# A change to a kernel

A Trainium2 kernel in Tile for eight cores. Each change is traced through the code before it is run; then its result is given, and at the end why.

## The inputs

From the reference program:

~~~python
D_MODEL = 2048
BATCH = 1
SEQ = 1024
DEPTH = 1
HEAD_DIM = 64
N_HEADS_DIL = 12
DIL_PATTERNS = ((128, 1), (512, 4), (2048, 16))
DIL_BLOCK = 128
N_HEADS_GLA = 4
GLA_DK = 128
GLA_DV = 256
GLA_GATE_RANK = 16
GLA_TAU = 16.0
GLA_CHUNK = 64
N_HEADS_MEM = 4
MEM_LEN = 256
REL_BUCKETS = 32
REL_MAX_DIST = 2048
EPS = 1e-6
NEG_INF = -1e30
D_DIL = N_HEADS_DIL * HEAD_DIM
D_GLA_K = N_HEADS_GLA * GLA_DK
D_GLA_V = N_HEADS_GLA * GLA_DV
D_MEM = N_HEADS_MEM * HEAD_DIM
D_MIX = D_DIL + D_GLA_V + D_MEM
IN_SIZES = (D_DIL, D_DIL, D_DIL,
            D_GLA_K, D_GLA_K, D_GLA_V,
            GLA_GATE_RANK,
            D_MEM,
            D_MIX)
D_IN_PROJ = sum(IN_SIZES)
IN_SPLIT_IDX = tuple(int(i) for i in np.cumsum(IN_SIZES)[:-1])
kernel_name = "hybrid_dilated_gla_memory_block"
_drawn_inputs = setup_float32
def setup_float32(seed: int = 0) -> dict:
    key = jax.random.key(0)
    ks = jax.random.split(key, 12)
    nrm = lambda k, shape, s: jax.random.normal(k, shape, jnp.float32) * s
    return {
        "x": nrm(ks[0], (BATCH, SEQ, D_MODEL), 1.0),
        "mem": nrm(ks[1], (BATCH, MEM_LEN, D_MODEL), 1.0),
        "norm_pre_w": 1.0 + nrm(ks[2], (DEPTH, D_MODEL), 0.02),
        "w_in": nrm(ks[3], (DEPTH, D_MODEL, D_IN_PROJ), D_MODEL ** -0.5),
        "rel_bias": nrm(ks[4], (REL_BUCKETS, N_HEADS_DIL), 0.1),
        "w_gla_gate2": nrm(ks[5], (DEPTH, GLA_GATE_RANK, D_GLA_K), GLA_GATE_RANK ** -0.5),
        "b_gla_gate": nrm(ks[6], (DEPTH, D_GLA_K), 0.1),
        "gla_norm_w": 1.0 + nrm(ks[7], (DEPTH, GLA_DV), 0.02),
        "mem_norm_w": 1.0 + nrm(ks[8], (DEPTH, D_MODEL), 0.02),
        "w_mem_kv": nrm(ks[9], (DEPTH, D_MODEL, 2 * D_MEM), D_MODEL ** -0.5),
        "w_out": nrm(ks[10], (DEPTH, D_MIX, D_MODEL), D_MIX ** -0.5),
        "norm_post_w": 1.0 + nrm(ks[11], (DEPTH, D_MODEL), 0.02),
    }
def setup_float32(seed=0):
    import zlib
    import numpy as np
    out = dict(_drawn_inputs(seed))
    spreads = {}
    factors = {'rel_bias': 6.885, 'gla_norm_w': 4.005, 'mem_norm_w': 8.0, 'norm_post_w': 4.111}
    for name, (base, spread) in spreads.items():
        noise = np.random.default_rng([zlib.crc32(name.encode()), seed]).standard_normal(out[name].shape)
        drawn = base * np.exp(spread * noise) if base else spread * noise
        out[name] = __import__('jax').numpy.asarray(drawn.astype(out[name].dtype))
    for name, factor in factors.items():
        out[name] = (out[name] * factor).astype(out[name].dtype)
    return out
def setup_inputs():
    return {k: jnp.asarray(v).astype(jnp.bfloat16) for k, v in setup_float32(0).items()}
~~~

## The kernel

This version passes the check below. Parts that the changes do not touch are left out, as marked.

~~~python
import itertools
import math
import ml_dtypes
import numpy as np
from concourse import bass, mybir
from concourse.libnrt import (
    TRN2_NUM_CORES_PER_NODE,
    PhysicalAddress,
    get_dma_mask_from_physical,
    logical_to_physical_core_id,
)
from concourse.kernels.custom_comms.operand import DstId, remote_transfer
BF16 = mybir.dt.bfloat16
F32 = mybir.dt.float32
AF = mybir.ActivationFunctionType
ALU = mybir.AluOpType
AX = mybir.AxisListType
POOL = mybir.EngineType.Pool
EPS = 1e-6
NEG = -1e30
NH = 3
def input_shard_spec():
    grp = ("core_a", "core_b")
    return {
        "x": (None, "hbm", None),
        "mem": (None, "hbm", None),
        "rel_bias": (None, grp),
        "w_gla_gate2": (None, None, grp),
        "b_gla_gate": (None, grp),
    }
def bucket(dist):
    n = np.maximum(dist, 1).astype(np.float32)
    large = 16 + (
        np.log(n / np.float32(16)) / np.float32(math.log(2048 / 16)) * np.float32(16)
    ).astype(np.int32)
    large = np.minimum(large, 31)
    return np.where(dist < 16, dist, large)
# ... lines 38 to 55 left out
def phys_of(node):
    return [
        logical_to_physical_core_id(lg, node, trn_type="TRN2")
        for lg in range(TRN2_NUM_CORES_PER_NODE)
    ]
def transfer(arm, rank, mask, sem, src, dst):
    lg = arm.logical - arm.logical % 8 + rank
    base = arm.pa.phys - arm.pa.phys % TRN2_NUM_CORES_PER_NODE
# ... lines 64 to 72 left out
        src=src,
        dst=dst,
    )
def legal_mask(arm, rank):
    lg = arm.logical - arm.logical % 8 + rank
    phys = logical_to_physical_core_id(lg % TRN2_NUM_CORES_PER_NODE, arm.node_id_4 & 1, trn_type="TRN2")
    return get_dma_mask_from_physical(arm.pa.phys % TRN2_NUM_CORES_PER_NODE, phys)
def spread(arm, ranks):
    masks, taken = {}, 0
    for k in sorted(ranks, key=lambda k: bin(legal_mask(arm, k)).count("1")):
        free = legal_mask(arm, k) & ~taken
        per = 8 if bin(legal_mask(arm, k)).count("1") == 16 else 4
        mine = [e for e in range(16) if free >> e & 1][:per]
        assert len(mine) == per
        masks[k] = sum(1 << e for e in mine)
        taken |= masks[k]
    return masks
class Plan:
    def __init__(self, banks):
        self.steps, self.banks, self.ahead = {}, banks, 0.0
    def add(self, name, eng, cost, fn, needs=(), bank=None, frees=None, idle=False):
        assert name not in self.steps
        for n in needs:
            assert n in self.steps, (name, n)
        self.steps[name] = dict(name=name, eng=eng, cost=cost, fn=fn, needs=list(needs), bank=bank, frees=frees, idle=idle, ahead=self.ahead)
# ... lines 98 to 137 left out
def kernel(tc, ins, outs):
    nc = tc.nc
    out = outs[0]
    V, S, T, G = nc.vector, nc.scalar, nc.tensor, nc.gpsimd
# ... lines 142 to 165 left out
    ):
        def acc(name, shape=(128, 512), dt=F32):
            return accp.tile(list(shape), dt, name=name, tag="acc")
        turn = itertools.count()
        def tmp(shape, dt, name, bank=None):
            return tmpp.tile(shape, dt, name=name, tag=f"tmp{next(turn) % 5 if bank is None else bank}")
        vpre = sb.tile([16, 128], BF16, name="vpre", tag="th", bufs=2)
# ... lines 173 to 175 left out
        ident = sb.tile([128, 128], BF16, name="ident")
        vecs = sb.tile([35, 128], BF16, name="vecs")
# ... lines 178 to 182 left out
        rb = sb.tile([32, 3], BF16, name="rb")
        gd(out=rb[:], in_=ins["rel_bias"][:, :])
        tab = sb.tile([35, 768], BF16, name="tab", tag="rden0")
        gd(out=tab[:], in_=tab_d[:, :])
        W = w_in[0].rearrange("(k q) c -> q k c", q=128)
        WM = w_mem[0].rearrange("(k q) c -> q k c", q=128)
        Wk = sb.tile([128, 16, 320], BF16, name="Wk", tag="A0")
        Wq = sb.tile([128, 16, 320], BF16, name="Wq", tag="A1")
        Wv = sb.tile([128, 16, 512], BF16, name="Wv", tag="w16")
        Wqk = sb.tile([128, 16, 256], BF16, name="Wqk", tag="Wqk")
        Wg = sb.tile([128, 16, 576], BF16, name="Wg")
        Wm = sb.tile([128, 16, 128], BF16, name="Wm", tag="row", bufs=5)
        xr = [sb.tile([128, 2048], BF16, name=f"xr{t}", tag="row", bufs=5) for t in range(4)]
        def load_v(k0):
            ks = slice(k0, k0 + 8)
            d(out=Wv[:, ks, 0:256], in_=W[:, ks, ds(3328 + 256 * p, 256)])
            d(out=Wv[:, ks, 256:512], in_=W[:, ks, ds(1536 + 192 * p, 256)])
        def load_x(t):
            w = 1024 if t == 0 else 2048
            for c0 in range(0, 2048, w):
                d(out=xr[t][:, c0 : c0 + w], in_=x[0, 128 * t : 128 * t + 128, c0 : c0 + w])
# ... lines 204 to 214 left out
        eps = sb.tile([128, 1], F32, name="eps")
        V.memset(eps[:], EPS)
        onesm = sb.tile([128, 512], BF16, name="onesm")
        G.memset(onesm[:], 1.0)
        reset = sb.tile([128, 512], BF16, name="reset")
        G.memset(reset[:], 1.0)
        G.memset(reset[:, 0:512:64], 0.0)
        vrow = sb.tile([128, 4, 384], BF16, name="vrow")
        vph = sb.tile([128, 4, 384], BF16, name="vph")
        G.memset(vrow[:], 1.0)
        G.memset(vph[:], 1.0)
        mvx = sb.tile([128, 2, 128], BF16, name="mvx")
        G.memset(mvx[:], 1.0)
        nvec = sb.tile([128, 35], F32, name="nvec")
        nwb = sb.tile([128, 16], BF16, name="nwb")
        mwb = sb.tile([128, 16], BF16, name="mwb")
        npre = sb.tile([128, 16], F32, name="npre")
        bg = nvec[:, 34:35]
        def columns():
            vp = tmp([128, 35], BF16, "vp")
            T.transpose(vp[:], vecs[:], ident[0:35, 0:35])
            V.tensor_copy(out=nvec[:], in_=vp[:])
            V.tensor_copy(out=mwb[:], in_=nvec[:, 16:32])
        def pre_columns():
            vp = tmp([128, 16], BF16, "vpp")
            T.transpose(vp[:], vpre[:], ident[0:16, 0:16])
            V.tensor_copy(out=npre[:], in_=vp[:])
            V.tensor_copy(out=nwb[:], in_=vp[:])
        rbx = sb.tile([35, 3, 32], BF16, name="rbx")
        G.memset(rbx[:], 1.0)
        bsrc = sb.tile([96, 2, 384], F32, name="bsrc", tag="st")
        bias1 = sb.tile([128, 3, 256], F32, name="bias1")
        bias23 = sb.tile([128, 3, 256], F32, name="bias23")
        def bias_tiles():
# ... lines 249 to 257 left out
            bd = nc.dram_tensor("bias_scratch", [96, pitch], F32, kind="Internal")
# ... lines 259 to 264 left out
        cst = sb.tile([128, 640], BF16, name="cst")
# ... lines 266 to 268 left out
        rt = sb.tile([128, 2], F32, name="rt")
        d(out=rt[:], in_=rt_d[ds(pid, 1), :, :].rearrange("o q c -> (o q) c"))
        g2w = sb.tile([16, 128], BF16, name="g2w")
        gd(out=g2w[:], in_=ins["w_gla_gate2"][0])
        mr = sb.tile([128, 2048], BF16, name="mr", tag="row", bufs=5)
# ... lines 274 to 278 left out
        def stats_tiles(tag):
            ss = sb.tile([128, 4], F32, name=f"ss_{tag}")
            ja = sb.tile([128, 1024], BF16, name=f"ja_{tag}", tag="PT", bufs=2)
            jv = sb.tile([128, 1024], BF16, name=f"jv_{tag}", tag="PT", bufs=2)
            rstds[tag] = sb.tile([128, 2], F32, name=f"rstd_{tag}")
            return ss, ja, jv, rstds[tag]
        def square_v(jv, row, ss, c, lo, hi):
            V.tensor_tensor_reduce(
                out=jv[:, 0 : hi - lo], in0=row[:, lo:hi], in1=row[:, lo:hi], scale=1.0, scalar=0.0,
                op0=ALU.mult, op1=ALU.add, accum_out=ss[:, c : c + 1],
            )
        def square_s(ja, row, ss, c, lo, hi):
            S.activation(out=ja[:, 0 : hi - lo], in_=row[:, lo:hi], func=AF.Square, accum_out=ss[:, c : c + 1])
        def rsqrt(rstd, ss):
            S.activation(out=rstd[:, 1:2], in_=ss[:, 0:1], func=AF.Ln, scale=1.0 / 2048, bias=rstd[:, 0:1])
            S.activation(out=rstd[:, 1:2], in_=rstd[:, 1:2], func=AF.Exp, scale=-0.5)
        def rest_of(rstd, ss):
            V.tensor_scalar(out=rstd[:, 0:1], in0=ss[:, 1:2], scalar1=1.0 / 2048, scalar2=EPS, op0=ALU.mult, op1=ALU.add)
        def stats(row, tag):
            ss, ja, jv, rstd = stats_tiles(tag)
            square_s(ja, row, ss, 0, 0, 1024)
            square_v(jv, row, ss, 1, 1024, 2048)
            rest_of(rstd, ss)
            rsqrt(rstd, ss)
        def stats_first(row, tag):
            ss, ja, jv, rstd = stats_tiles(tag)
            for h0 in (0, 1024):
                square_s(ja[:, h0 // 2 : h0 // 2 + 512], row, ss, h0 // 512, h0, h0 + 512)
                square_v(jv[:, h0 // 2 : h0 // 2 + 512], row, ss, h0 // 512 + 1, h0 + 512, h0 + 1024)
            V.tensor_reduce(out=ss[:, 0:1], in_=ss[:], axis=AX.X, op=ALU.add)
            S.activation(out=rstd[:, 1:2], in_=ss[:, 0:1], func=AF.Ln, scale=1.0 / 2048, bias=eps[:])
            S.activation(out=rstd[:, 1:2], in_=rstd[:, 1:2], func=AF.Exp, scale=-0.5)
        def scale(row, tag):
            rstd = rstds[tag]
            for c0 in (0, 1024):
                V.tensor_scalar(
                    out=row[:, c0 : c0 + 1024], in0=row[:, c0 : c0 + 1024], scalar1=rstd[:, 1:2], scalar2=None, op0=ALU.mult
                )
        xT = sb.tile([128, 16, 512], BF16, name="xT")
# ... lines 318 to 331 left out
        def xrest(t):
            for i in range(8):
                S.activation(
                    out=xT[:, 8 + i, 128 * t : 128 * t + 128], in_=xps[t][:, i, :], func=AF.Copy, scale=npre[:, 8 + i : 9 + i]
                )
        gv = sb.tile([128, 4, 256], BF16, name="gv")
        kglr = sb.tile([128, 512], BF16, name="kglr")
        k12 = sb.tile([128, 512], BF16, name="k12")
        qz = [sb.tile([128, 512], BF16, name=f"qz{h}") for h in range(4)]
        qb = [sb.tile([128, 512], BF16, name=f"qb{h}") for h in range(3)]
        HP = (slice(64, 128), slice(0, 64), slice(64, 128), slice(0, 64))
        NHP = (slice(0, 64), slice(64, 128), slice(0, 64), slice(64, 128))
# ... lines 344 to 347 left out
        krz = sb.tile([128, 2, 4, 128], BF16, name="krz")
        G.memset(krz[64:128, 0], 0.0)
        G.memset(krz[0:64, 1], 0.0)
        rk12 = sb.tile([128, 512], BF16, name="rk12")
        rk0 = sb.tile([128, 512], BF16, name="rk0")
        rvph = sb.tile([128, 4, 384], BF16, name="rvph")
        rvl = sb.tile([128, 384], BF16, name="rvl")
        rst = sb.tile([128, 256], BF16, name="rst")
        mkvs, rmkv = (sb.tile([128, 128], BF16, name=n) for n in ("mkvs", "rmkv"))
        def mm(o, l, r, k):
            T.matmul(o, l, r, start=(k == 0), stop=(k == 15))
        def full(W_, c0, name):
            ps = acc(name)
            for k in range(16):
                mm(ps[:], W_[:, k, c0 : c0 + 128], xT[:, k, :], k)
            return ps
        jobs, due = [], []
        def job(W_, c0, name, done):
            ps = []
            def step(k):
                if k == 0:
                    ps.append(acc(name))
                mm(ps[0][:], W_[:, k, c0 : c0 + 128], xT[:, k, :], k)
                if k == 15:
                    done(ps[0])
            jobs.extend((step, k) for k in range(16))
        def later(n, fn):
            due.append([n, fn])
        def tick():
            for e in due:
                e[0] -= 1
            for e in [e for e in due if e[0] <= 0]:
                due.remove(e)
                e[1]()
        def fill(n):
            for _ in range(n):
                if jobs:
                    step, k = jobs.pop(0)
                    step(k)
                tick()
        def ph(ap, c):
            return ap[:, c:512:4]
        mg = sb.tile([128, 2, 512], BF16, name="mg")
        md = sb.tile([128, 2, 512], BF16, name="md")
        on = [sb.tile([128, 512], BF16, name=f"on{i}") for i in range(2)]
        vbs = {}
        def vpart(t, k0, k1, c0=0, c1=448):
            if t not in vbs:
                vbs[t] = acc(f"v{t}")
            for k in range(k0, k1):
                T.matmul(
                    vbs[t][:, c0:c1], xT[:, k, 128 * t : 128 * t + 128], Wv[:, k, c0:c1],
                    start=(k == 0 and c0 == 0), stop=(k == 15 and c1 == 448), skip_group_check=True,
                )
        def vout(t):
            vb = vbs[t]
            V.tensor_copy(out=vrow[:, t, 64:192], in_=vb[:, 256:384])
            V.tensor_copy(out=vrow[:, t, 320:384], in_=vb[:, 384:448])
            last = S.copy(out=gv[:, t, :], in_=vb[:, 0:256])
            d(out=vph[32 * t : 32 * t + 32, :, 64:192], in_=vrow[:, t, 64:192])
            d(out=vph[32 * t : 32 * t + 32, :, 320:384], in_=vrow[:, t, 320:384])
            return last
        states = sb.tile([128, 8, 256], BF16, name="states")
# ... lines 411 to 417 left out
        def pair_send(sem, items):
            for arm in tc.SwitchCoreId([POOL], n=128):
                mate = (arm.logical % 8) ^ 1
                cc.remote_dma_fused([transfer(arm, mate, m, cc.sems[sem], a, b) for m, a, b in items])
            cc.wait_inc(cc.sems[sem], 16, acquire=[b for _, _, b in items])
        ENG = {mybir.EngineType.PE, mybir.EngineType.DVE, mybir.EngineType.Activation, mybir.EngineType.Pool}
        order = tc.manual_schedule(engines=ENG)
        order.__enter__()
        warm = sb.tile([128, 512], BF16, name="warm", tag="th", bufs=2)
        V.memset(warm[:], 0.5)
        wp = tmp([128, 512], F32, "wp")
        def warm_up(n):
            for _ in range(n):
                T.matmul(wp[:], warm[:, 0:128], warm[:], start=True, stop=True)
# ... lines 432 to 472 left out
        wo = sb.tile([128, 16, 512], BF16, name="wo", tag="w16")
        memT = sb.tile([128, 16, 128], BF16, name="memT", tag="row", bufs=5)
        def gf(name):
            return sb.tile([128, 512], F32, name=name, tag="gf", bufs=4)
        def keys0(ps):
            S.copy(out=kglr[:], in_=ps[:])
        def keys12(ps):
            nonlocal key_copy
            key_copy = V.tensor_copy(out=k12[:], in_=ps[:])
            pair_send(0, [(0x00FF, k12[:], rk12[:]), (0xFF00, kglr[:], rk0[:])])
        key_copy = None
        kt, qt, qf = (sb.tile([128, 512], BF16, name=n) for n in ("kt", "qt", "qf"))
# ... lines 485 to 491 left out
        def held(after=None, **kw):
            ld = d(**kw)
            tc.add_manual_dep(
                ld.ins, (after or key_copy).ins.name,
                mybir.DependencyInfo(mybir.DependencyClass.Sync, mybir.DependencyReason.DATA),
                reason="keys first",
            )
# ... lines 499 to 503 left out
        def mem_rows(g):
            pt = tmp([128, 8, 128], BF16, f"mtp{g}")
            for i in range(8):
                k = 8 * g + i
                T.transpose(pt[:, i, :], mr[:, 128 * k : 128 * k + 128], ident[:])
            V.tensor_tensor(
                out=memT[:, 8 * g : 8 * g + 8, :], in0=pt[:], in1=mwb[:, 8 * g : 8 * g + 8].unsqueeze(2).to_broadcast([128, 8, 128]), op=ALU.mult
            )
# ... lines 512 to 516 left out
        S.activation(out=az[:], in_=zp[:], func=AF.Abs, bias=bg)
        V.tensor_scalar(out=la[:], in0=zp[:], scalar1=bg, scalar2=0.0, op0=ALU.add, op1=ALU.min)
        fill(3)
        S.activation(out=az[:], in_=az[:], func=AF.Exp, scale=-1.0)
        S.activation(out=az[:], in_=az[:], func=AF.Ln, bias=1.0)
# ... lines 522 to 531 left out
        wpost = sb.tile([128, 512], BF16, name="wpost")
        held(out=wpost[:], in_=ins["norm_post_w"][0:1, ds(512 * p, 512)].to_broadcast([128, 512]))
        V.tensor_tensor_scan(out=cf[:], data0=onesm[:], data1=la[:], initial=0.0, op0=ALU.mult, op1=ALU.add)
        eb, enb, ef = (sb.tile([128, 512], BF16, name=n) for n in ("eb", "enb", "ef"))
        dec = sb.tile([128, 8], F32, name="dec")
        S.activation(out=enb[:], in_=cb[:], func=AF.Exp, scale=-1.0 / 16)
        S.activation(out=eb[:], in_=cb[:], func=AF.Exp, scale=1.0 / 16)
        S.activation(out=dec[:], in_=cb[:, 63:512:64], func=AF.Exp, scale=1.0 / 16)
        S.activation(out=ef[:], in_=cf[:], func=AF.Exp, scale=1.0 / 16)
        bias1m = sb.tile([128, 3, 256], F32, name="bias1m")
# ... lines 542 to 553 left out
        xres = sb.tile([128, 4, 512], BF16, name="xres", tag="row", bufs=5)
# ... lines 555 to 558 left out
        def bank_tile(name, shape, dt, fn):
            def go_(bank):
                t_[name] = tmp(shape, dt, name, bank)
                fn(t_[name])
            return go_
        fills, evacs = [], []
        def project(name, W_, c0, evac, cols=None, shared=False):
            w = cols or slice(0, 512)
            n = w.stop - w.start
            for k in range(0, 16, 512 // n):
                def step(k=k):
                    if k == 0 and not shared:
                        t_[name] = acc(name, (128, n))
                    for i in range(k, k + 512 // n):
                        mm(t_[name][:], W_[:, i, c0 : c0 + 128], xT[:, i, w], i)
# ... lines 574 to 580 left out
        def q_evac(h, bank, prev):
            add(f"qz{h}", "ACT", 0.48, lambda: S.activation(out=qz[h][HP[h], :], in_=t_[bank][HP[h], :], func=AF.Copy, scale=0.125), prev)
            if h < 3:
                add(f"qb{h}", "DVE", 0.35, lambda: V.tensor_copy(
                    out=qb[h][HP[h], :].rearrange("q (b c j) -> q b j c", b=4, c=4),
                    in_=qz[h][HP[h], :].rearrange("q (b j c) -> q b j c", b=4, c=4),
                ), [f"qz{h}"])
        def ev_t2(last):
            q_evac(0, "t2", [last])
            q_evac(3, "t2", [last])
            evacs.append(["qz0", "qz3"])
        def ev_gq(last):
            add("qt", "DVE", 0.6, lambda: V.scalar_tensor_tensor(out=qt[:], in0=t_["gq"][:], scalar=dks, in1=eb[:], op0=ALU.mult, op1=ALU.mult), [last])
            add("qf", "DVE", 0.6, lambda: V.scalar_tensor_tensor(out=qf[:], in0=t_["gq"][:], scalar=dks, in1=ef[:], op0=ALU.mult, op1=ALU.mult), [last])
            evacs.append(["qt", "qf"])
        def ev_t0(last):
            q_evac(1, "t0", [last])
            q_evac(2, "t0", [last])
            evacs.append(["qz1", "qz2"])
        def ev_gk(last):
            add("kt", "DVE", 0.6, lambda: V.tensor_tensor(out=kt[:], in0=t_["gk"][:], in1=enb[:], op=ALU.mult), [last])
            evacs.append(["kt"])
        for q in range(4):
            def mkv_(q=q):
                for k in range(4 * q, 4 * q + 4):
                    mm(t_["mkv"][:], Wm[:, k, :], memT[:, k, :], k)
# ... lines 607 to 613 left out
        def mvp_(t):
            T.transpose(t[:, 0, :], mkvs[64:128, :], ident[64:128, 64:128])
            T.transpose(t[:, 1, :], rmkv[64:128, :], ident[64:128, 64:128])
# ... lines 617 to 620 left out
        def kr_(t):
            for i in range(4):
                T.transpose(t[:, 128 * i : 128 * i + 128], kt[:, 128 * i : 128 * i + 128], ident[:])
# ... lines 624 to 627 left out
        for n in range(8):
            t, hf = divmod(n, 2)
            if hf == 0:
                def up_(u, t=t):
                    for i in range(2):
                        T.matmul(u[:, i, :], krz[:, i, t, :], gv[:, t, :], start=True, stop=True, skip_group_check=True)
                add(f"u{t}", "PE", 0.27, bank_tile(f"u{t}", [128, 2, 256], F32, up_), ["kz0", "kz1"], bank=f"u{t}")
            def tn_(n=n, t=t, hf=hf):
                tn = tns[n] = sb.tile([128, 256], F32, name=f"tn{n}", tag=f"tn{n % 3}")
                u = t_[f"u{t}"][:, hf, :]
                if n == 0:
                    V.tensor_copy(out=tn[:], in_=u)
                else:
                    V.scalar_tensor_tensor(out=tn[:], in0=tns[n - 1][:], scalar=dec[:, n - 1 : n], in1=u, op0=ALU.mult, op1=ALU.add)
            add(f"tn{n}", "DVE", 0.4, tn_, [f"u{t}"] + ([f"tn{n - 1}"] if n else []) + ([f"st{n - 3}"] if n > 2 else []), frees=f"u{t}" if hf else None)
            add(f"st{n}", "ACT", 0.4, lambda n=n: S.activation(out=states[:, n, :], in_=tns[n][:], func=AF.Copy, scale=dec[:, n : n + 1]), [f"tn{n}"])
        def send_states():
            pair_send(2, [(0xFFFF, states[:, 7, :], rst[:])])
            e1.__exit__(None, None, None)
        add("sends", "POOL", 0.3, send_states, ["st7", "sendm"])
        rr = sb.tile([128, 2, 3, 2, 512], BF16, name="rr", tag="st")
        rd, rg = rr[:, 0], rr[:, 1]
        ssr = sb.tile([128, 2, 4, 2], F32, name="ssr")
        e2 = sent = None
        def enter():
            nonlocal e2, cc, sent
            e2 = tc.collective(replica_groups=[list(range(8))], shared_outs=[rr[:], ssr[:, 0, 1:4], x21[:], x31[:]], sems=11, alternate_barrier_sems=True)
            cc = e2.__enter__()
            sent = cc.sems[8]
        def near(arm, rank):
            lm = legal_mask(arm, rank)
            me = arm.logical % 8
            return [e for e in range(16) if lm >> e & 1][(8 * (me // 2 % 2) if bin(lm).count("1") == 16 else 0):][:8]
        def put(sem, pairs, acquire, count, senders=range(8), last=False, wait=True, split=(8,)):
            for arm in tc.SwitchCoreId([POOL], n=512):
                me = arm.logical % 8
                pp_, r = divmod(me, 2)
                if me == 0:
                    if wait:
                        cc.wait_inc(cc.sems[sem], count, acquire=acquire)
                    continue
                if me not in senders:
                    continue
                taken = near(arm, 0)
                masks = [sum(1 << e for e in taken[sum(split[:k]) : sum(split[: k + 1])]) for k in range(len(pairs))]
                cc.remote_dma_fused([
                    transfer(arm, 0, m, cc.sems[sem], src, dst(pp_, r)) for m, (src, dst) in zip(masks, pairs)
                ], local_sem=sent)
                cc.wait_inc(sent, sum(split), acquire_for_writing=[src for src, _ in pairs], block_collective=last)
        fin3 = [sb.tile([128, 4, 512], BF16, name=f"fin3{r}", tag="row", bufs=5) for r in range(2)]
        x21, x31 = (sb.tile([128, 4, 512], BF16, name=f"x{t}1", tag="row", bufs=5) for t in (2, 3))
        sm2, sm3 = (sb.tile([128, 2, 4, 3], F32, name=f"sm{t}") for t in (2, 3))
# ... lines 680 to 682 left out
        for i, z in enumerate((*fin3, sm3, sm2), 2):
            add(f"zero{i}", "POOL", 1.9, lambda z=z: G.memset(z[:], 0.0), ["enter"])
        add("sendx", "POOL", 0.6, lambda: put(
            10, [(xres[:, 2, :], lambda q, r: x21[:, q, :]), (xres[:, 3, :], lambda q, r: x31[:, q, :])],
            [x21[:], x31[:]], 32, senders=(1, 3, 5, 7), split=(4, 4),
        ), ["enter"])
        add("rst", "WIRE", 2.3, lambda: None, ["sends"])
        rstm = sb.tile([128, 256], BF16, name="rstm")
        add("rstm", "DVE", 0.2, lambda: V.tensor_scalar(out=rstm[:], in0=rst[:], scalar1=rt[:, 0:1], scalar2=None, op0=ALU.mult), ["rst"])
        def quad_send(sem, src, dst, acquire):
            for arm in tc.SwitchCoreId([POOL], n=512):
                me = arm.logical % 8
                peers = {j: 2 * ((me // 2) ^ j) + me % 2 for j in (1, 2, 3)}
                masks = spread(arm, peers.values())
                cc.remote_dma_fused([
                    transfer(arm, k, masks[k], cc.sems[sem], src, dst(j)) for j, k in peers.items()
                ], local_sem=sent)
                cc.wait_inc(sent, sum(bin(m).count("1") for m in masks.values()), acquire_for_writing=[src])
            cc.wait_inc(cc.sems[sem], 16, acquire=acquire)
        project("t2", Wq, 0, ev_t2)
        project("gq", Wqk, 128, ev_gq)
        project("t0", Wq, 128, ev_t0)
        def finish(name, bank, olo, mi, val, slot, before=()):
            ov, dv = slice(olo, olo + 64), slice(64 - olo, 128 - olo)
            def ln():
                t_["rd" + name] = sb.tile([128, 512], F32, name=f"rd_{name}", tag="rden" + slot)
                S.activation(out=t_["rd" + name][ov, :], in_=t_[bank][dv, :], func=AF.Ln)
            rd_ = lambda: t_["rd" + name][ov, :]
            add("rl" + name, "ACT", 0.48, ln, [val, *before])
            add("re" + name, "ACT", 0.52, lambda: S.activation(out=rd_(), in_=rd_(), func=AF.Exp, scale=-1.0), ["rl" + name])
            add("on" + name, "DVE", 0.6, lambda: V.tensor_tensor(out=on[mi][ov, :], in0=t_[bank][ov, :], in1=rd_(), op=ALU.mult), ["re" + name], frees=bank)
        def head(h):
            kh, rkh = (kglr, rk0) if h == 0 else (k12, rk12)
            L = M = Mn = J = P = PT = None
            reds = []
            for pi, pair in enumerate(((1, 2), (3, 0), (4, 5), (6, 7))):
# ... lines 719 to 735 left out
                for i, u in enumerate(pair):
                    def red(i=i, u=u, bank=bank):
                        nonlocal L, M
                        if L is None:
                            L = sb.tile([128, 8, 256], F32, name=f"L{h}", tag=f"A{h % 2}")
                            M = sb.tile([128, 8], F32, name=f"M{h}", tag="M", bufs=3)
                        bt = bias23[:, h, :] if u > 3 else (bias1m if u == 0 else bias1)[:, h, :]
                        V.tensor_tensor_reduce(
                            out=L[:, u, :], in0=t_[bank][:, i, :], in1=bt, scale=1.0, scalar=-3e38,
                            op0=ALU.add, op1=ALU.max, accum_out=M[:, u : u + 1],
                        )
                    before = [f"P{h - 2}{k}" for k in range(8)] if h > 1 else []
                    add(f"r{h}{u}", "DVE", 0.345, red, [bank] + before, frees=bank if i else None)
                    reds.append(f"r{h}{u}")
            def maxima():
                nonlocal Mn
                Mn = sb.tile([128, 8], BF16, name=f"Mn{h}", tag="Mn", bufs=3)
                V.tensor_scalar(out=Mn[:], in0=M[:], scalar1=-1.0, scalar2=None, op0=ALU.mult)
            def exchange(mp):
                for b in range(4):
                    T.matmul(mp[:, b, :], selt[:, b, :], Mn[:], start=True, stop=True, skip_group_check=True)
            def joint():
                nonlocal J
                J = sb.tile([128, 8], F32, name=f"J{h}", tag="J", bufs=3)
                mp = t_[f"mp{h}"]
                for c in range(4):
                    cs = slice(32 * c, 32 * c + 32)
                    V.tensor_tensor(out=J[cs, 0:4], in0=Mn[cs, 0:4], in1=mp[cs, :, 4 + c], op=ALU.min)
                    V.tensor_tensor(out=J[cs, 4:8], in0=Mn[cs, 4:8], in1=mp[cs, :, c], op=ALU.min)
# ... lines 765 to 767 left out
            for u in range(8):
                def expo(u=u):
                    nonlocal P
                    if P is None:
                        P = sb.tile([128, 8, 256], BF16, name=f"P{h}", tag=f"P{h % 2}")
                    S.activation(out=P[:, u, :], in_=L[:, u, :], func=AF.Exp, bias=J[:, u : u + 1])
                add(f"P{h}{u}", "ACT", 0.4, expo, [f"J{h}"] + ([f"w{h - 2}{g}" for g in range(2)] if h > 1 else []))
            for g in range(2):
                def turned(pp, g=g):
                    for i in range(4):
                        for s_ in range(2):
                            T.transpose(pp[:, i, s_, :], P[:, 4 * g + i, 128 * s_ : 128 * s_ + 128], ident[:])
                def keep(g=g):
                    nonlocal PT
                    if PT is None:
                        PT = sb.tile([128, 8, 2, 128], BF16, name=f"PT{h}", tag=f"PTh{h % 2}")
                    V.tensor_copy(out=PT[:, 4 * g : 4 * g + 4], in_=t_[f"w{h}{g}"][:])
                add(f"w{h}{g}", "PE", 0.53, bank_tile(f"w{h}{g}", [128, 4, 2, 128], BF16, turned), [f"P{h}{4 * g + i}" for i in range(4)], bank=f"w{h}{g}")
                add(f"pt{h}{g}", "DVE", 0.6, keep, [f"w{h}{g}"] + ([f"val{h - 2}"] if h > 1 else []), frees=f"w{h}{g}")
            def values(ob):
                hv = slice(128 * h, 128 * h + 128)
                for u in (1, 2, 3, 0, 4, 5, 6, 7):
# ... lines 790 to 796 left out
                    for s_ in range(2):
                        T.matmul(
                            od, vs[s_], PT[:, u, s_, :],
                            start=(u == 1 and s_ == 0), stop=(u == 7 and s_ == 1),
                            skip_group_check=True,
                        )
# ... lines 803 to 807 left out
        Pm = sb.tile([128, 4, 256], BF16, name="Pm", tag="PT", bufs=2)
        PTm = sb.tile([128, 4, 2, 128], BF16, name="PTm", tag="PT", bufs=2)
        for g in range(2):
            def mlog(lp, g=g):
                for i in range(2):
                    t = 2 * g + i
                    for c, keys in enumerate((mkvs, rmkv)):
                        T.matmul(
                            lp[:, i, 128 * c : 128 * c + 128], qz[3][:, 128 * t : 128 * t + 128], keys[:],
                            start=True, stop=True, skip_group_check=True,
                        )
            def mmax(g=g):
                t_[f"nm{g}"] = sb.tile([128, 2], F32, name=f"nm{g}", tag="nm", bufs=4)
                V.tensor_reduce(out=t_[f"nm{g}"][:], in_=t_[f"lm{g}"][:], axis=AX.X, op=ALU.max, negate=True)
# ... lines 822 to 827 left out
        def mturn(pp):
            for t in range(4):
                for s_ in range(2):
                    T.transpose(pp[:, t, s_, :], Pm[:, t, 128 * s_ : 128 * s_ + 128], ident[:])
        def mval(ob):
            for s_ in range(2):
                T.matmul(ob[:].rearrange("q (a b) -> q a b", b=128), mvx[:, s_, :], PTm[:, :, s_, :], start=(s_ == 0), stop=(s_ == 1))
# ... lines 835 to 838 left out
        def scores(ap_):
            for t in range(4):
                sl = slice(128 * t, 128 * t + 128)
                T.matmul(ap_[:, sl], kt[:, sl], qt[:, sl], start=True, stop=True, skip_group_check=True)
        at = sb.tile([128, 512], BF16, name="at")
# ... lines 844 to 848 left out
        def square_tile(i):
            sq[i] = sb.tile([128, 512], BF16, name=f"sq{i}", tag="th", bufs=2)
            return sq[i][:]
        gn = [sb.tile([128, 512], BF16, name=f"gn{i}", tag=("eb", "enb")[i]) for i in range(2)]
        for i in range(2):
            def outs_(g_, i=i):
                dv = slice(128 * i, 128 * i + 128)
                for t in range(4):
                    sl = slice(128 * t, 128 * t + 128)
                    T.matmul(g_[:, sl], gv[:, t, dv], at[:, sl], start=(t == 0), stop=False, skip_group_check=True)
                for n in range(1, 8):
                    sl = slice(64 * n, 64 * n + 64)
                    T.matmul(g_[:, sl], states[:, n - 1, dv], qt[:, sl], start=False, stop=False, skip_group_check=True)
                T.matmul(g_[:], rstm[:, dv], qf[:], start=False, stop=True, skip_group_check=True)
            add(f"go{i}", "PE", 0.77, bank_tile(f"go{i}", [128, 512], F32, outs_), ["at", "rstm", "qf", "st6"], bank=f"go{i}")
        def rounded():
            t_["gob"] = sb.tile([128, 512], BF16, name="gob", tag="PT", bufs=2)
            V.tensor_copy(out=t_["gob"][:], in_=t_["go0"][:])
        add("gob", "DVE", 0.6, rounded, ["go0", "ppm"])
        add("sq0", "DVE", 0.33, lambda: V.tensor_tensor(out=square_tile(0), in0=t_["gob"][:], in1=t_["gob"][:], op=ALU.mult), ["gob"])
        add("sq1", "ACT", 0.48, lambda: S.activation(out=square_tile(1), in_=t_["go1"][:], func=AF.Square), ["go1"])
        def sums(ssp):
            T.matmul(ssp[:], onesm[:, 0:128], sq[0][:], start=True, stop=True)
        add("sqs", "DVE", 0.33, lambda: V.tensor_tensor(out=sq[0][:], in0=sq[0][:], in1=sq[1][:], op=ALU.add), ["sq0", "sq1"])
        add("ssp", "PE", 0.27, bank_tile("ssp", [128, 512], F32, sums), ["sqs"], bank="ssp")
        grs = gf("grs")
        add("gr0", "ACT", 0.57, lambda: S.activation(out=grs[:], in_=t_["ssp"][:], func=AF.Ln, scale=1.0 / 256, bias=eps[:]), ["ssp"], frees="ssp")
# ... lines 876 to 884 left out
        def gate_tile(i, kind):
            if "gx" not in t_:
                t_["gx"] = sb.tile([128, 2, 4, 512], BF16, name="gx", tag="Wqk")
            return t_["gx"][:, kind, i, :]
        th_ = [gf("th23"), gf("th01")]
        N_ = 0.06 + 256 / 950
        A_ = 0.06 + 256 / 1100
        def gate(i, hf, cols, other, ready, dst, land, sem):
            name = f"gp{i}{hf}"
            src = dst[:, cols]
            g = lambda: gate_tile(i, 0)[:, cols]
            b = lambda: gate_tile(i, 1)[:, cols]
            e = th_[i < 2][:, 256 * (i % 2) : 256 * (i % 2) + cols.stop - cols.start]
            def ev(last):
                if hf == 0:
                    add(f"g{name}", "DVE", N_, lambda: V.tensor_scalar(out=g(), in0=t_[name][:], scalar1=-60.0, scalar2=None, op0=ALU.max), [last])
                    add(f"e{name}", "ACT", A_, lambda: S.activation(out=e, in_=g(), func=AF.Exp, scale=-1.0), [f"g{name}"])
                    add(f"l{name}", "ACT", A_, lambda: S.activation(out=e, in_=e, func=AF.Ln, bias=1.0), [f"e{name}"])
                    add(f"b{name}", "ACT", A_, lambda: S.activation(out=b(), in_=e, func=AF.Exp, scale=-1.0), [f"l{name}"])
                    add(f"o{name}", "DVE", 0.2, lambda: V.tensor_tensor(out=g(), in0=g(), in1=other[:, cols], op=ALU.mult), [f"e{name}"] + ready)
                    add(f"m{name}", "DVE", 0.2, lambda: V.tensor_tensor(out=src, in0=b(), in1=g(), op=ALU.mult), [f"b{name}", f"o{name}"])
                    evacs.append([f"g{name}"])
                else:
                    add(f"b{name}", "ACT", A_, lambda: S.activation(out=b(), in_=t_[name][:], func=AF.Tanh, scale=0.5), [last, "tanh"])
                    add(f"g{name}", "DVE", N_, lambda: V.scalar_tensor_tensor(out=g(), in0=t_[name][:], scalar=0.5, in1=other[:, cols], op0=ALU.mult, op1=ALU.mult), [last, f"b{name}"] + ready, frees=name if i > 1 else None)
                    add(f"m{name}", "DVE", N_, lambda: V.scalar_tensor_tensor(out=src, in0=b(), scalar=1.0, in1=g(), op0=ALU.add, op1=ALU.mult), [f"b{name}", f"g{name}"])
                    if i < 2:
                        evacs.append([f"g{name}", f"b{name}"])
                add(f"send{name}", "POOL", 0.3, lambda: quad_send(sem, src, lambda j: land[:, j - 1, cols], [land[:, :, cols]]), [f"m{name}", "enter"])
                add(f"wire{name}", "WIRE", 4.0 if hf == 0 else 2.0, lambda: None, [f"send{name}"])
            return ev
        for hf in range(2):
            rows = slice(256 * hf, 256 * hf + 256)
            if hf == 1:
                add("tanh", "ACT", 1.3, lambda: S.preload_act_table_set("exp_and_others"), [f"bgp{i}0" for i in range(4)] + ["rem", "reh0", "reh1", "reh2"])
            for i, c0 in ((2, 320), (3, 448), (1, 0), (0, 128)):
                if hf == 1 and i < 2:
                    rows = slice(256, 384)
                other, ready, dst, land = {
# ... lines 924 to 927 left out
                }[i]
                project(f"gp{i}{hf}", Wg, c0, gate(i, hf, rows, other, ready, dst, land, 4 * hf + i), rows, shared=hf == 1 and i > 1)
        plan.run({"DVE": 1.5, "ACT": 2.0})
        S.preload_act_table_set("natural_log_exp_and_others")
        fin2 = [sb.tile([128, 4, 512], BF16, name=f"fin2{r}", tag=f"P{r}") for r in range(2)]
        for z in fin2:
            V.memset(z[:], 0.0)
        x20 = sb.tile([128, 4, 512], BF16, name="x20", tag="PTh0")
        yr = sb.tile([128, 4], F32, name="yr")
        yw = {}
        def yk(y, t, j, i, first=False, last=False, cols=slice(0, 512)):
            src = (md if i < 2 else mg)[:, i % 2, :] if j == 0 else (rd if i < 2 else rg)[:, j - 1, i % 2, :]
            T.matmul(y[:], src[:, 128 * t : 128 * t + 128], wo[:, 4 * j + i, cols], start=first, stop=last)
        snd2, snd3 = (sb.tile([128, 512], BF16, name=f"snd{t}", tag=("eb", "enb")[t - 2]) for t in (2, 3))
        def norm_steps(t):
            tr = sb.tile([128, 1], F32, name=f"tr{t}", tag="nm", bufs=4)
            V.tensor_reduce(out=tr[:], in_=ssr[:, t].rearrange("q a b -> q (a b)"), axis=AX.X, op=ALU.add)
            S.activation(out=yr[:, t : t + 1], in_=tr[:], func=AF.Ln, scale=1.0 / 2048, bias=eps[:])
            yield
            S.activation(out=yr[:, t : t + 1], in_=yr[:, t : t + 1], func=AF.Exp, scale=-0.5)
            V.scalar_tensor_tensor(
                out=xres[:, t, :], in0=yw[t][:], scalar=yr[:, t : t + 1], in1=xres[:, t, :], op0=ALU.mult, op1=ALU.add
            )
            yield
        def send_rows(t, sem, rows=slice(0, 128)):
            put(
                sem, [(xres[rows, t, :], lambda q, r: fin[r][t][rows, 512 * q : 512 * q + 512])],
                [fin[0][t][rows, 512:2048], fin[1][t][rows]], 56,
            )
        def square_rows(c, src, w, to):
            jk = sb.tile([128, 512], BF16, name=f"jk{c}", tag="th", bufs=2)
            return S.activation(out=jk[:, 0:w], in_=src, func=AF.Square, accum_out=to)
        def send_rows_by_relay(t, sem, sem2):
            for arm in tc.SwitchCoreId([POOL], n=512):
                me = arm.logical % 8
                pp_, r = divmod(me, 2)
                dst = fin[r][t][:, 512 * pp_ : 512 * pp_ + 512]
                if me == 0:
                    cc.wait_inc(cc.sems[sem], 40, acquire=[
                        fin[0][t][:, 1024:1536], fin[1][t][:, 0:512], fin[1][t][:, 1024:1536],
                        fin[0][t][0:64, 512:1024], fin[1][t][0:64, 512:1024],
                    ])
                    continue
                rows_ = slice(0, 64 if pp_ == 1 else 128)
                to, s_ = (me - 2, sem2) if pp_ == 3 else (0, sem)
                cc.remote_dma_fused([
                    transfer(arm, to, sum(1 << e for e in near(arm, to)), cc.sems[s_], xres[rows_, t, :], dst[rows_])
                ], local_sem=sent)
                cc.wait_inc(sent, 8, acquire_for_writing=[xres[rows_, t, :]])
        def send_late(t, sem):
            rows_, cols = slice(64, 128), slice(512, 1024)
            for arm in tc.SwitchCoreId([POOL], n=512):
                me = arm.logical % 8
                pp_, r = divmod(me, 2)
                if me == 0:
                    cc.wait_inc(cc.sems[sem], 16, acquire=[fin[0][t][rows_, cols], fin[1][t][rows_, cols]])
                elif pp_ == 1:
                    cc.remote_dma_fused([
                        transfer(arm, 0, sum(1 << e for e in near(arm, 0)), cc.sems[sem], xres[rows_, t, :], fin[r][t][rows_, cols])
                    ], local_sem=cc.sems[10])
                    cc.wait_inc(cc.sems[10], 8, acquire_for_writing=[xres[rows_, t, :]])
        def relay(t, sem):
            for arm in tc.SwitchCoreId([POOL], n=512):
                me = arm.logical % 8
                pp_, r = divmod(me, 2)
                if me == 0:
                    cc.wait_inc(cc.sems[sem], 16, acquire=[fin[0][t][:, 1536:2048], fin[1][t][:, 1536:2048]])
                elif pp_ == 2:
                    rows_ = fin[r][t][:, 1536:2048]
                    cc.wait_inc(cc.sems[sem], 8, acquire=[rows_])
                    cc.remote_dma_fused([
                        transfer(arm, 0, sum(1 << e for e in near(arm, 0)), cc.sems[sem], rows_, rows_)
                    ], local_sem=cc.sems[10])
                    cc.wait_inc(cc.sems[10], 8, acquire_for_writing=[rows_])
        def piece(t, cols, name):
            y = acc(name, (128, cols.stop - cols.start))
            n = [(j, i) for i in (2, 3, 1, 0) for j in range(4)]
            for q, (j, i) in enumerate(n):
                yk(y, t, j, i, first=q == 0, last=q == 15, cols=cols)
            return y
        def rows(t):
            yw[t] = gf(f"yw{t}")
            for k, cols in enumerate((slice(0, 384), slice(384, 512))):
                y = piece(t, cols, f"y{t}{k}")
                square_rows(10 * t + k, y[:], cols.stop - cols.start, ssr[:, t, 0, k : k + 1])
                V.tensor_tensor(out=yw[t][:, cols], in0=y[:], in1=wpost[:, cols], op=ALU.mult)
            quad_send(t or 9, ssr[:, t, 0], lambda j: ssr[:, t, j], [ssr[:, t, 1:4]])
        def raw_rows(t, k, cols, last=False):
            y = piece(t, cols, f"y{t}{k}")
            snd, sm, fin_ = raw[t][:3]
            def data():
                V.tensor_tensor(out=snd[:, cols], in0=y[:], in1=wpost[:, cols], op=ALU.mult)
                put(4 + t, [(snd[:, cols], lambda q, r: fin_[r][:, q, cols])], [], 0, wait=False, last=last and t == 3)
            def sums():
                square_rows(10 * t + k, y[:], cols.stop - cols.start, sm[:, 0, 0, k : k + 1])
                if last:
                    put(
                        6 if t == 2 else 12, [(sm[:, 0, 0], lambda q, r: sm[:, r, q])], [sm[:, 0, 1:4], sm[:, 1]], 7,
                        wait=t == 3, split=(1,),
                    )
            for step in (sums, data) if last and t == 3 else (data, sums):
                step()
        def await_rows(t, pieces):
            sm, fin_ = raw[t][1:3]
            put(
                4 + t, [], [fin_[0][:, 1:4], fin_[1][:]] + ([sm[:, 0, 1:4], sm[:, 1]] if t == 2 else []),
                56 * pieces + (7 if t == 2 else 0), senders=(),
            )
        turned = [(0, 0), (0, 1), (0, 2), (0, 3)]
        rs, dg, blocks = {}, {}, {}
        def stats(t):
            sm = raw[t][1]
            q3 = rs[t] = sb.tile([128, 2], F32, name=f"q{t}")
            V.tensor_reduce(out=q3[:], in_=sm[:].rearrange("q r a b -> q r (a b)"), axis=AX.X, op=ALU.add)
            S.activation(out=q3[:], in_=q3[:], func=AF.Ln, scale=1.0 / 2048, bias=eps[:])
            S.activation(out=q3[:], in_=q3[:], func=AF.Exp, scale=-0.5)
        def diagonal(t):
            dg[t] = sb.tile([128, 128], BF16, name=f"dg{t}")
            S.activation(out=dg[t][:], in_=ident[:], func=AF.Copy, scale=rs[t][:, 0:1])
        def x_part(t, ns=range(4)):
            for n in ns:
                r, q = turned[n]
                blocks[t, n] = acc(f"blk{t}{n}") if t == 3 and n else tmp([128, 512], F32, f"blk{t}{n}", n if t == 2 else 4)
                T.matmul(blocks[t, n][:], ident[:], raw[t][3 + r][:, q, :], start=True, stop=False, skip_group_check=True)
        def y_part(t, ns=range(4)):
            snd, _, fin_ = raw[t][:3]
            for n in ns:
                r, q = turned[n]
                T.matmul(blocks[t, n][:], dg[t][:], fin_[r][:, q, :] if r or q else snd[:], start=False, stop=True, skip_group_check=True)
        def dve_blocks(t, qs):
            fin_, x1_ = raw[t][2], raw[t][4]
            for q in qs:
                V.scalar_tensor_tensor(
                    out=x1_[:, q, :], in0=fin_[1][:, q, :], scalar=rs[t][:, 1:2], in1=x1_[:, q, :], op0=ALU.mult, op1=ALU.add
                )
        def pool_blocks(t, rq):
            for r, q in rq:
                y_, x_ = raw[t][2][r][:, q, :], raw[t][3 + r][:, q, :]
                G.tensor_tensor(out=y_, in0=y_, in1=rs[t][:, r : r + 1].to_broadcast([128, 512]), op=ALU.mult)
                G.tensor_tensor(out=x_, in0=x_, in1=y_, op=ALU.add)
        def act_blocks(t, ns):
            for n in ns:
                r, q = turned[n]
                S.copy(out=raw[t][3 + r][:, q, :], in_=blocks[t, n][:])
        def late_projs():
            lp = {}
            for i, c0 in ((1, 0), (0, 128)):
                lp[i] = tmp([128, 128], F32, f"gp{i}2", i)
                for k in range(16):
                    mm(lp[i][:], Wg[:, k, c0 : c0 + 128], xT[:, k, late], k)
            return lp
        late = slice(384, 512)
        x30 = sb.tile([128, 4, 512], BF16, name="x30", tag="Wqk")
        raw = {2: (snd2, sm2, fin2, x20, x21), 3: (snd3, sm3, fin3, x30, x31)}
        def late_gates(lp):
            gx2 = sb.tile([128, 2, 2, 128], BF16, name="gx2", tag="PT", bufs=2)
            g, b = ([gx2[:, kind, i, :] for i in range(2)] for kind in range(2))
            e = [th_[1][:, 256 * i : 256 * i + 128] for i in range(2)]
            def low(i):
                V.tensor_scalar(out=g[i], in0=lp[i][:], scalar1=-60.0, scalar2=None, op0=ALU.max)
            def exp(i):
                S.activation(out=e[i], in_=g[i], func=AF.Exp, scale=-1.0)
            def ln(i):
                S.activation(out=e[i], in_=e[i], func=AF.Ln, bias=1.0)
            def times(i):
                V.tensor_tensor(out=g[i], in0=g[i], in1=on[i][:, late], op=ALU.mult)
            def send(i):
                V.tensor_tensor(out=md[:, i, late], in0=b[i], in1=g[i], op=ALU.mult)
                quad_send(3 if i else 9, md[:, i, late], lambda j: rd[:, j - 1, i, late], [rd[:, :, i, late]])
# ... lines 1097 to 1106 left out
            times(0)
            ln(0)
            next(norm)
            send_rows_by_relay(1, 5, 2)
            S.activation(out=b[0], in_=e[0], func=AF.Exp, scale=-1.0)
            send(0)
        for t in range(2):
            rows(t)
            if t == 0:
                e2.__exit__(None, None, None)
                f0, f1 = (sb.tile([128, 2, 2048], BF16, name=f"fin{t}", tag=f"A{t}") for t in range(2))
                fin = [[f0[:, r], f1[:, r]] for r in range(2)]
                e3 = tc.collective(
                    replica_groups=[list(range(8))],
                    shared_outs=[rd[:, :, :, late], ssr[:, 1, 1:4], f0[:], f1[:], fin2[0][:], fin2[1][:], fin3[0][:], fin3[1][:], sm2[:, 0, 1:4], sm2[:, 1], sm3[:, 0, 1:4], sm3[:, 1]],
                    sems=13,
                    alternate_barrier_sems=True,
                )
                cc = e3.__enter__()
                sent = cc.sems[8]
                d(out=x20[:].rearrange("q a b -> q (a b)"), in_=x[0, 256:384, :])
                d(out=x30[:].rearrange("q a b -> q (a b)"), in_=x[0, 384:512, :])
            if t == 0:
                for _ in norm_steps(0):
                    pass
        send_rows(0, 4)
        late_gates(late_projs())
        raw_rows(2, 0, slice(0, 256))
        raw_rows(2, 1, slice(256, 512), last=True)
        relay(1, 2)
        send_late(1, 11)
        await_rows(2, 2)
        stats(2)
        diagonal(2)
# ... lines 1141 to 1143 left out
        dve_blocks(2, (1,))
        raw_rows(3, 2, slice(384, 512), last=True)
        for n in range(4):
            x_part(2, (n,))
# ... lines 1148 to 1151 left out
        pool_blocks(2, ((1, 3),))
        await_rows(3, 3)
        stats(3)
        diagonal(3)
# ... lines 1156 to 1181 left out
~~~

## The check

Each version is built for the chip and then run in the instruction-level simulator with its race detector on. The run must end, and the outputs must be finite and agree with the reference within bounds. A version can fail by a data race, a semaphore race, a deadlock, NaN or inf, wrong values, a read of memory that it has not written, or a refusal by the build. The simulator fills memory that was never written with NaN and refuses most reads of bytes that still belong to an earlier tile. Tile gives a tile its slot at its first write; tiles of one tag take their slots in the order in which the code first writes them, while other ready work may be reordered; a deadlock over slots is found when the kernel is built.

## Change 1, to the kernel above

~~~diff
--- before.py
+++ after.py
@@ -954,9 +954,10 @@
                 sem, [(xres[rows, t, :], lambda q, r: fin[r][t][rows, 512 * q : 512 * q + 512])],
                 [fin[0][t][rows, 512:2048], fin[1][t][rows]], 56,
             )
-        def square_rows(c, src, w, to):
-            jk = sb.tile([128, 512], BF16, name=f"jk{c}", tag="th", bufs=2)
-            return S.activation(out=jk[:, 0:w], in_=src, func=AF.Square, accum_out=to)
+        def square_rows(c, src, w, to, junk=None):
+            if junk is None:
+                junk = sb.tile([128, 512], BF16, name=f"jk{c}", tag="th", bufs=2)[:, 0:w]
+            return S.activation(out=junk, in_=src, func=AF.Square, accum_out=to)
         def send_rows_by_relay(t, sem, sem2):
             for arm in tc.SwitchCoreId([POOL], n=512):
                 me = arm.logical % 8
@@ -1021,18 +1022,12 @@
             def sums():
                 square_rows(10 * t + k, y[:], cols.stop - cols.start, sm[:, 0, 0, k : k + 1])
                 if last:
-                    put(
-                        6 if t == 2 else 12, [(sm[:, 0, 0], lambda q, r: sm[:, r, q])], [sm[:, 0, 1:4], sm[:, 1]], 7,
-                        wait=t == 3, split=(1,),
-                    )
-            for step in (sums, data) if last and t == 3 else (data, sums):
+                    put(t + 10 if t == 2 else 13, [(sm[:, 0, 0], lambda q, r: sm[:, r, q])], [sm[:, 0, 1:4], sm[:, 1]], 7, split=(1,))
+            for step in (sums, data) if last else (data, sums):
                 step()
         def await_rows(t, pieces):
-            sm, fin_ = raw[t][1:3]
-            put(
-                4 + t, [], [fin_[0][:, 1:4], fin_[1][:]] + ([sm[:, 0, 1:4], sm[:, 1]] if t == 2 else []),
-                56 * pieces + (7 if t == 2 else 0), senders=(),
-            )
+            fin_ = raw[t][2]
+            put(4 + t, [], [fin_[0][:, 1:4], fin_[1][:]], 56 * pieces, senders=())
         turned = [(0, 0), (0, 1), (0, 2), (0, 3)]
         rs, dg, blocks = {}, {}, {}
         def stats(t):
@@ -1119,7 +1114,7 @@
                 e3 = tc.collective(
                     replica_groups=[list(range(8))],
                     shared_outs=[rd[:, :, :, late], ssr[:, 1, 1:4], f0[:], f1[:], fin2[0][:], fin2[1][:], fin3[0][:], fin3[1][:], sm2[:, 0, 1:4], sm2[:, 1], sm3[:, 0, 1:4], sm3[:, 1]],
-                    sems=13,
+                    sems=14,
                     alternate_barrier_sems=True,
                 )
                 cc = e3.__enter__()
~~~

### Trace

1. The diff, hunk by hunk.
 - `square_rows` gains `junk=None`. With no junk it makes the `jk{c}` tile (tag `th`, bufs 2) and slices it `[:, 0:w]`.
 - In `raw_rows`, the sums `put` moves to semaphore `t + 10` for t == 2 and 13 for t == 3, and `wait=t == 3` is dropped, so `wait` takes its default, True.
 - In `raw_rows`, the order is (sums, data) for every last piece, where before it was so for t == 3 only.
 - `await_rows` no longer acquires sm2 and loses the +7.
 - The third collective goes from `sems=13` to `sems=14`.

2. `square_rows`. Does any printed caller pass `junk`? `rows` passes four arguments, `square_rows(10 * t + k, y[:], w, ssr...)`, and so does `sums`. Both therefore take the `None` branch. The output is `jk[:, 0:w]`, the same bytes, name and tag as before: jk0, jk1, jk10, jk11, jk20, jk21, and so on. For w = 256 it is a [128, 256] BF16 SBUF operand with a PSUM input on ScalarE, and the Trainium skill lets ScalarE read PSUM. No instruction changes here.

3. Semaphore indices inside e3. Does 12 or 13 meet another user?
 - `rows(1)` runs after `e3.__enter__()` and calls `quad_send(t or 9, ...)`, which is semaphore 1.
 - `send_rows(0, 4)` uses 4. `send_rows_by_relay(1, 5, 2)` uses 5 and 2. `relay(1, 2)` uses 2.
 - `late_gates` uses 3 and 9. `send_late(1, 11)` uses 11.
 - Data for t = 2 and 3 uses 6 and 7. The local counters are `sent` = `cc.sems[8]` and `cc.sems[10]`.
 - The sums use 2 + 10 = 12 and 13.
 The largest index is 13, and `sems=14` gives 0 to 13. Before, t = 3 used 12 of 13 semaphores; it has now moved, so 12 belongs to t = 2 alone. Nothing printed shares 12 or 13.

4. Counts on semaphore 12. In `put`, cores 1 to 7 are senders. With `split=(1,)` and one pair, the mask is the first engine of `near(arm, 0)`, one bit. Seven senders with one engine each make 7 increments on core 0, and core 0 executes `cc.wait_inc(cc.sems[sem], count, ...)` with count 7. Each sender waits `cc.wait_inc(sent, sum(split), ...)`, which is 1, matching its single engine. Semaphore 13 works the same way, as the t == 3 branch did on 12. A wait for 7 is met only when all seven have arrived.

5. Counts on semaphore 6. `raw_rows(2, 0)` and `raw_rows(2, 1)` each send data with the default `split=(8,)`: 7 × 8 = 56 per piece, 112 in all. `await_rows(2, 2)` now waits 56 × 2 = 112. The former figure of 119 included the 7 sums, which no longer land on 6. For t = 3, `await_rows(3, 3)` still waits 168, three pieces of 56; its arithmetic is unaltered because the +7 was conditional on t == 2. If the +7 had stayed the wait would hang, but it is gone from the new expression.

6. Is sm2 still guarded before it is read? `stats(2)` reduces all of `sm[:]` on VectorE into `rs[2]`. The remote bytes on core 0 are `sm[:, 0, 1:4]` and `sm[:, 1]`: r = 0 with q = 1..3, and r = 1 with q = 0..3, seven slots for seven senders. `await_rows` used to acquire them. Now the sums `put` does, through its `acquire` list `[sm[:, 0, 1:4], sm[:, 1]]`, which is reached because `wait` is True. That acquisition is written inside `raw_rows(2, 1, ..., last=True)`, ahead of `stats(2)`, so the read depends on it. The fin2 blocks keep their acquisition in `await_rows`: `fin_[0][:, 1:4], fin_[1][:]`.

7. Are the bytes sent complete? The source is `sm[:, 0, 0]`, a [128, 4, 3] tile's block reduced to [128, 3]. Column 0 comes from jk20 (piece 0), column 1 from jk21 just before the `put`, and column 2 from the zeroing in `for i, z in enumerate((*fin3, sm3, sm2), 2)`. The `put` follows `square_rows` in `sums`, so Tile orders the remote read after the accumulator write. On cores other than 0 the unreceived slots are zeros, hence finite. Nothing unwritten is read.

8. The swapped order for t = 2. Before, DVE wrote `snd` and Pool sent it, then ACT squared. Now ACT reads `y` first, then DVE reads it. Both only read the PSUM tile, and by the language's same-bank tracking the two engines are serialized; the Trainium skill counts reads against reads as collisions, so that serialization matters and stays. `snd[:, 256:512]` is still written before its own `put`. Both readers run on queues that the new wait, issued on Pool, does not occupy.

9. Can core 0's new Pool wait deadlock? On core 0, Pool now stops in `raw_rows(2, 1)` until all sums arrive. What must core j's Pool finish first? Its earlier printed Pool work is `send_rows(0, 4)`, the relay send and the quad sends of `late_gates`, and the data of piece 0. The quad sends wait 16 from their three peers, core 0 among them for even cores, but core 0 issues its share earlier in its own Pool order. Relay senders announce a count only on `sent`. `relay`, which waits on core 6 or 7's rows, comes after on every core. Core 0 owes nothing between its wait and the sums. Its own data `put` has `wait=False` and only continues. Parts of `late_gates` are left out, but they precede this point and are unchanged by the diff.

10. Can core j block sending to core 0? It sends sums, waits 1 on `sent`, then sends data and waits 8. Each `sent` wait precedes the next send using `sent`, so increments from different sends cannot mix. Piece 0's data waited 8 before the sums as well. `send_late` and `relay` use local semaphore 10, each followed by its own wait.

11. Last send and exit. `last=last and t == 3` still marks only the t = 3 data `put`; for t = 3 the order was already (sums, data), so the block-collective mark stays after the sums. The exit of e3 is in lines left out and receives no altered operand beyond the count of semaphores. One more semaphore is small beside the printed 11 and 13; how many the other collectives hold cannot be totalled.

12. Weighing. No step found a fault. The riskiest new access is `stats(2)` reading the seven remotely written slots of sm2, now guarded only by the separate semaphore 12. It is closed by `cc.wait_inc(cc.sems[sem], count, acquire=acquire)` with seven single increments and the list naming just those slots, while 112 matches the data on semaphore 6. The new wait on core 0's Pool has no cycle. The forecast is a pass; the residual risk lies in the unseen exit lines and the semaphore allotment.

Verdict before the run: it passes the check (chance of passing: 88 in 100).

### Result

The version passed the check.

## Why change 1 passed

A near version deadlocked:

~~~text
concourse.bass_interp.DeadlockException: Deadlock detected!
 Core 0 deadlocked waiting for Sem117 (DVE_88), sem=178 is_ge 179 in instruction I-20464
 Core 0 deadlocked waiting for Sem111 (collective_10_88), sem=128 is_ge 135 in instruction I-58416
~~~

From that version to this one:

~~~diff
--- before.py
+++ after.py
@@ -1029,10 +1029,4 @@
             fin_ = raw[t][2]
             put(4 + t, [], [fin_[0][:, 1:4], fin_[1][:]], 56 * pieces, senders=())
-        def await_rows(t, pieces):
-            sm, fin_ = raw[t][1:3]
-            put(
-                4 + t, [], [fin_[0][:, 1:4], fin_[1][:]] + ([sm[:, 0, 1:4], sm[:, 1]] if t == 2 else []),
-                56 * pieces + (7 if t == 2 else 0), senders=(),
-            )
         turned = [(0, 0), (0, 1), (0, 2), (0, 3)]
         rs, dg, blocks = {}, {}, {}
~~~

The easiest break was moving the t == 2 sums off semaphore 6 while something still counted them there. On core 0, semaphore 6 receives only data: seven senders, eight engines each, two pieces, 7 × 8 × 2 = 112. The new `put(4 + t, [], [fin_[0][:, 1:4], fin_[1][:]], 56 * pieces, senders=())` announces exactly that. The seven sums land on semaphore 12, where `raw_rows` announces 7 and names `[sm[:, 0, 1:4], sm[:, 1]]`, so `stats(2)` still waits for those bytes.

The near version kept the old `await_rows` after the new one. Python binds the later definition, so it announced 112 + 7 = 119 on semaphore 6 while the sums went to 12. The message shows the gap: `sem=128 is_ge 135` is 7 short, and with 16 counts already on that hardware semaphore (an inference) it reads 112 against 119. The `DVE_88` wait, one short, is likely a knock-on of the stalled reader.

The deciding rules are that the last definition wins (Python) and that buffers in `acquire=` wait for the announced count (settled from the tools' source).

The trace in hindsight. The forecast was right. Step 5 decided it: it recounted 112 and said that a kept +7 would hang, which the near run shows. Step 6 closed the sm2 read.

False: step 9's "Pool now stops in `raw_rows(2, 1)`"; without `block_collective` this wait executes nothing itself, and later accesses to the acquired buffers wait for the count. Step 10's "Each `sent` wait precedes the next send using `sent`" fails likewise: it delays later writes of the source. Step 8's "new wait, issued on Pool" and step 12's "new wait on core 0's Pool" are the same error, as is step 9's reading of the quad sends' 16 as something Pool stops for. Step 9's list of earlier Pool work also omits the quad send of `rows(1)`. Step 7's "a [128, 4, 3] tile's block" should be [128, 2, 4, 3].

Step 9 partly rested on left-out `late_gates` lines, step 11 on the unseen exit; the pass settles, for the simulator, the doubt over `sems=14`.

To carry over. When increments move to another semaphore, recount every announced total on the old one and move the acquired buffers with them; then check that no later definition of the same helper restores the old total.
